# A change to a kernel

A Trainium2 kernel in Tile. Each change is traced through the code before it is run; then its result is given, and at the end why.

## The inputs

From the reference program:

~~~python
D_MODEL = 1024
BATCH = 1
SEQ = 512
DEPTH = 1
N_BRANCHES = 4
BRANCH_WIDTH = D_MODEL // N_BRANCHES
LRU_CONV = 4
LRU_BLOCKS = 8
LRU_BLOCK = BRANCH_WIDTH // LRU_BLOCKS
LRU_C = 8.0
POOL_WINDOWS = (2, 4, 8, 16)
POOL_GROUP = BRANCH_WIDTH // len(POOL_WINDOWS)
HGRN_HEADS = 4
HGRN_DK = BRANCH_WIDTH // HGRN_HEADS
HGRN_DV = BRANCH_WIDTH // HGRN_HEADS
HGRN_CHUNK = 64
SCONV_WIDTH = 3
D_FF = 4 * D_MODEL
N_MIX_SLOTS = 10
IN_WIDTH = N_MIX_SLOTS * BRANCH_WIDTH + N_BRANCHES * D_MODEL
EPS = 1e-6
kernel_name = "hybrid_gated_mixer_trunk"
_drawn_inputs = setup_inputs
def setup_inputs(seed: int = 0) -> dict:
    key = jax.random.key(seed)
    ks = jax.random.split(key, 24)
    f32 = jnp.float32
    W = BRANCH_WIDTH
    def nrm(k, shape, scale):
        return jax.random.normal(k, shape, f32) * scale
    def gain(k, shape):
        return 1.0 + 0.05 * jax.random.normal(k, shape, f32)
    u = jax.random.uniform(ks[12], (DEPTH, W), f32, minval=0.9, maxval=0.999)
    s = u ** (1.0 / LRU_C)
    lam = jnp.log(s) - jnp.log1p(-s)
    return {
        "x": jax.random.normal(ks[0], (BATCH, SEQ, D_MODEL), f32),
        "norm_mix_pre": gain(ks[1], (DEPTH, D_MODEL)),
        "norm_mix_post": gain(ks[2], (DEPTH, D_MODEL)),
        "norm_mlp_pre": gain(ks[3], (DEPTH, D_MODEL)),
        "norm_mlp_post": gain(ks[4], (DEPTH, D_MODEL)),
        "w_in": nrm(ks[5], (DEPTH, D_MODEL, IN_WIDTH), D_MODEL ** -0.5),
        "lru_conv_w": nrm(ks[6], (DEPTH, LRU_CONV, W), LRU_CONV ** -0.5),
        "lru_conv_b": nrm(ks[7], (DEPTH, W), 0.02),
        "lru_w_a": nrm(ks[8], (DEPTH, LRU_BLOCKS, LRU_BLOCK, LRU_BLOCK), LRU_BLOCK ** -0.5),
        "lru_b_a": nrm(ks[9], (DEPTH, W), 0.02),
        "lru_w_x": nrm(ks[10], (DEPTH, LRU_BLOCKS, LRU_BLOCK, LRU_BLOCK), LRU_BLOCK ** -0.5),
        "lru_b_x": nrm(ks[11], (DEPTH, W), 0.02),
        "lru_lambda": lam,
        "pool_w": nrm(ks[13], (DEPTH, len(POOL_WINDOWS), POOL_GROUP, POOL_GROUP), POOL_GROUP ** -0.5),
        "pool_scale": 1.0 + 0.1 * jax.random.normal(ks[14], (DEPTH, W), f32),
        "hgrn_lower_bound": nrm(ks[15], (DEPTH, W), 0.5),
        "hgrn_norm": gain(ks[16], (DEPTH, HGRN_DV)),
        "sconv_w": nrm(ks[17], (DEPTH, SCONV_WIDTH, W), SCONV_WIDTH ** -0.5),
        "w_branch": nrm(ks[18], (DEPTH, N_BRANCHES, W, D_MODEL), W ** -0.5),
        "w_out": nrm(ks[19], (DEPTH, D_MODEL, D_MODEL), D_MODEL ** -0.5),
        "w_up": nrm(ks[20], (DEPTH, D_MODEL, D_FF), D_MODEL ** -0.5),
        "w_down": nrm(ks[21], (DEPTH, D_FF, D_MODEL), D_FF ** -0.5),
    }
def setup_inputs(seed=0):
    import zlib
    import numpy as np
    out = dict(_drawn_inputs(seed))
    spreads = {}
    factors = {'lru_b_a': 64.0, 'lru_b_x': 57.647, 'hgrn_norm': 3.186, 'lru_conv_b': 2.958}
    for name, (base, spread) in spreads.items():
        noise = np.random.default_rng([zlib.crc32(name.encode()), seed]).standard_normal(out[name].shape)
        drawn = base * np.exp(spread * noise) if base else spread * noise
        out[name] = jnp.asarray(drawn.astype(out[name].dtype))
    for name, factor in factors.items():
        out[name] = (out[name] * factor).astype(out[name].dtype)
    return out
~~~

## The kernel

This version passes the check below. Parts that the changes do not touch are left out, as marked.

~~~python
import math
from contextlib import ExitStack
import concourse.bass as bass
import concourse.tile as tile
from concourse import mybir
from concourse._compat import with_exitstack
F32 = mybir.dt.float32
F32R = mybir.dt.float32r
I32 = mybir.dt.int32
U8 = mybir.dt.uint8
AF = mybir.ActivationFunctionType
ALU = mybir.AluOpType
P = 128
T = 512
D = 1024
NK = D // P
NT = T // P
F = 4096
W = 256
EPS = 1e-6
CONV = 4
SCONV = 3
LRU_C = 8.0
WINS = (2, 4, 8, 16)
PAD = 16
TP = T + PAD
SLOT = {n: i for i, n in enumerate(
    ["a_x", "a_gate", "p_x", "c_q", "c_f", "c_i", "c_g", "s_b", "s_c", "s_x"])}
SLOT_ORDER = ["s_c", "s_x", "s_b", "p_x", "c_f", "c_q", "c_i", "c_g", "a_x", "a_gate"]
GATE_ORDER = [3, 1, 0, 2]
LEVELS = (1, 2, 4, 8, 16, 32, 64)
MASKED = (1, 2, 4, 8, 16)
GF = 4
NG = F // (GF * P)
PAR = {}
_o = 0
for _n, _w in (("gmix", 8), ("convw", 8), ("convb", 2), ("ba", 2), ("bx", 2), ("lam", 2),
               ("pscale", 2), ("lb", 2), ("hnorm", 1), ("sconv", 6), ("invw", 2), ("corr", 32)):
    PAR[_n] = (_o, _w)
    _o += _w
NPAR = _o
@with_exitstack
def tile_hybrid_trunk(ctx: ExitStack, tc: tile.TileContext, xT, xn, wts, par, bd, cst, msk, gains, out):
    nc = tc.nc
    act, dve, pool, pe = nc.scalar, nc.vector, nc.gpsimd, nc.tensor
    cp = ctx.enter_context(tc.tile_pool(name="cp", bufs=1))
    up = ctx.enter_context(tc.tile_pool(name="up", bufs=4))
    yp = ctx.enter_context(tc.tile_pool(name="yp", bufs=8))
    ap_ = ctx.enter_context(tc.tile_pool(name="ap", bufs=4))
    tp = ctx.enter_context(tc.tile_pool(name="tp", bufs=10))
    sp = ctx.enter_context(tc.tile_pool(name="sp", bufs=3))
    rp = ctx.enter_context(tc.tile_pool(name="rp", bufs=4))
    wp = ctx.enter_context(tc.tile_pool(name="wp", bufs=6))
    mp = ctx.enter_context(tc.tile_pool(name="mp", bufs=4, space=bass.MemoryType.PSUM))
    qp = ctx.enter_context(tc.tile_pool(name="qp", bufs=4, space=bass.MemoryType.PSUM))
    npool = ctx.enter_context(tc.tile_pool(name="np", bufs=2))
    cnt = [0]
    def nm(s):
        cnt[0] += 1
        return f"{s}_{cnt[0]}"
    def t_tile():
        return tp.tile([P, 2 * TP], F32, tag="t", name=nm("t"))
    def t_full():
        return t_tile()[:, : 2 * T].rearrange("p (c t) -> p c t", c=2)
    def t_pad():
        return t_tile().rearrange("p (c t) -> p c t", c=2)
    def s_tile(n=T):
        return sp.tile([P, T], F32, tag="s", name=nm("s"))[:, :n]
    def mm_bank():
        return mp.tile([P, T], F32, tag="mm", name=nm("mm"))
    def sm_bank():
        return qp.tile([P, T], F32, tag="sm", name=nm("sm"))
    def y_pair(shape):
        r = []
        for s in ("hi", "lo"):
            r.append(yp.tile([P, 2 * T], F32R, tag="y", name=nm("y" + s)))
        return r
    par_s = cp.tile([P, NPAR], F32, name="par_s")
    ident = cp.tile([P, P], F32, name="ident")
    ones = cp.tile([P, P], F32, name="ones")
    bd_s = cp.tile([P, 6, P], F32, name="bd_s")
    msk_s = cp.tile([P, 6, P], U8, name="msk_s")
    rstd_bc = cp.tile([P, T], F32, name="rstd_bc")
    sbd = cp.tile([P, 3, 2, P], F32, name="sbd")
    rst4 = cp.tile([P, NT], F32, name="rst4")
    mv4 = cp.tile([P, NT], F32, name="mv4")
    def prm(n, i=0, w=1):
        o, _ = PAR[n]
        return par_s[:, o + i : o + i + w]
    xt = []
    for hf in range(2):
        for kq in range(2):
            xt.append(ap_.tile([P, 4, 256], F32, tag="acc", name=nm("xt")))
# ... lines 94 to 96 left out
        raw = {}
        hl = {}
    NU = wts.shape[0]
    def load(n):
        while Wt.n_load < min(n, NU):
            i = Wt.n_load
            r = rp.tile([P, D], F32, tag="raw", name=nm("raw"))
            if i == 0:
                for q in range(2):
                    nc.sync.dma_start(r[:, q * 512 : (q + 1) * 512], wts[i, :, q * 512 : (q + 1) * 512])
            else:
                nc.sync.dma_start(r, wts[i])
            Wt.raw[i] = r
            Wt.n_load += 1
    def split(hi, lo, src):
        act.activation(hi, src, AF.Copy)
        dve.tensor_tensor(lo, src, hi.bitcast(F32), ALU.subtract)
    def prep(n):
        while Wt.n_prep < min(n, NU):
            i = Wt.n_prep
            load(i + 1)
            r = Wt.raw.pop(i)
            hi = wp.tile([P, D], F32R, tag="whi", name=nm("whi"))
            lo = wp.tile([P, D], F32R, tag="wlo", name=nm("wlo"))
            step = 512 if i == 0 else D
            for o in range(0, D, step):
                split(hi[:, o : o + step], lo[:, o : o + step], r[:, o : o + step])
            Wt.hl[i] = (hi, lo)
            Wt.n_prep += 1
            load(i + 4)
    use = [0]
    AHEAD = 4
    def unit():
        i = use[0]
        use[0] += 1
        prep(i + AHEAD)
        return Wt.hl.pop(i)
    def mm3(ps, lh, ll, rh, rl, first, last):
        pe.matmul(ps, lh, rh, start=first, stop=False)
        pe.matmul(ps, lh, rl, start=False, stop=False)
        pe.matmul(ps, ll, rh, start=False, stop=last)
    def newton(y, v, shape_n):
        sh = [P, shape_n]
        i1 = npool.tile(sh, I32, tag="ni", name=nm("ni"))
        h = npool.tile(sh, F32, tag="nh", name=nm("nh"))
        t = npool.tile(sh, F32, tag="nt", name=nm("nt"))
        dve.tensor_scalar(i1, v.bitcast(I32), 1, None, ALU.logical_shift_right)
        dve.tensor_scalar(y.bitcast(I32), i1, -1, 0x5F3759DF, ALU.mult, ALU.add)
        dve.tensor_scalar(h, v, -0.5, None, ALU.mult)
        for _ in range(3):
            dve.tensor_tensor(t, y, y, ALU.mult)
            dve.tensor_tensor(t, t, h, ALU.mult)
            dve.scalar_tensor_tensor(y, t, 1.5, y, ALU.add, ALU.mult)
    load(1)
    for i, (hf, kq) in enumerate(((0, 0), (0, 1), (1, 0), (1, 1))):
        eng = nc.scalar
        if i == 0:
            for q in range(2):
                eng.dma_start(xt[i][:, 2 * q : 2 * q + 2], xT[hf, kq, :, 2 * q : 2 * q + 2])
        else:
            eng.dma_start(xt[i], xT[hf, kq])
        if i == 0:
            nc.gpsimd.dma_start(par_s, par)
    load(3)
    nc.gpsimd.dma_start(ident, cst[0])
    xns = []
    for t in range(NT):
        xs = t_tile()[:, :D]
        nc.gpsimd.dma_start(xs, xn[t])
        xns.append(xs)
    nc.gpsimd.dma_start(bd_s, bd)
    msk_f = t_tile()[:, : 6 * P].rearrange("p (m t) -> p m t", m=6)
    nc.gpsimd.dma_start(msk_f, msk)
    pool.tensor_copy(msk_s, msk_f)
    pool.memset(ones, 1.0)
    pool.memset(sbd, 0.0)
    uh = [up.tile([P, 4, T], F32R, tag="u", name=nm("uh")) for _ in range(2)]
    ul = [up.tile([P, 4, T], F32R, tag="u", name=nm("ul")) for _ in range(2)]
    def U(lst, k, a=0, b=T):
        return lst[k // 4][:, k % 4, a:b]
    def xsplit(hf, k):
        src = xt[2 * hf + k // 4][:, k % 4, :]
        a, b = hf * 256, hf * 256 + 256
        g = prm("gmix", k)
        act.activation(U(uh, k, a, b), src, AF.Copy, scale=g)
        dve.scalar_tensor_tensor(U(ul, k, a, b), src, g, U(uh, k, a, b).bitcast(F32), ALU.mult, ALU.subtract)
    prep(1)
    for k in range(4):
        xsplit(0, k)
    prep(2)
    for k in range(4, 8):
        xsplit(0, k)
    prep(4)
    ssq = cp.tile([P, NT], F32, name="ssq")
    def do_rstd():
        for t in range(NT):
            dmp = t_tile()[:, :D]
            act.activation(dmp, xns[t], AF.Square, accum_out=ssq[:, t : t + 1])
        dve.tensor_scalar(mv4, ssq, 1.0 / D, EPS, ALU.mult, ALU.add)
        newton(rst4, mv4, NT)
        dg = s_tile().rearrange("p (c t) -> p c t", c=NT)
        for t in range(NT):
            dve.tensor_scalar(dg[:, t], ident, rst4[:, t : t + 1], None, ALU.mult)
        ps = sm_bank()
        pe.matmul(ps, ones, dg.rearrange("p c t -> p (c t)"), start=True, stop=True)
        dve.tensor_copy(rstd_bc, ps)
    banks = {}
    def first_slots():
        us = [[None, None], [None, None]]
        for hf in range(2):
            a, b = hf * 256, hf * 256 + 256
            for s in range(2):
                for c in range(2):
                    if hf == 0:
                        banks[s, c] = mm_bank()
                for h in range(2):
                    if hf == 0:
                        us[s][h] = unit()
                    wh, wl = us[s][h]
                    for kk in range(4):
                        k = 4 * h + kk
                        for c in range(2):
                            o = kk * W + c * P
                            mm3(banks[s, c][:, a:b], wh[:, o : o + P], wl[:, o : o + P],
                                U(uh, k, a, b), U(ul, k, a, b), k == 0, k == NK - 1)
                if hf == 0:
                    for k in range(4 * s, 4 * s + 4):
                        xsplit(1, k)
                    if s == 1:
                        do_rstd()
        return [[banks[s, c] for c in range(2)] for s in range(2)]
    def slot_mm():
        bs = [mm_bank(), mm_bank()]
        for h in range(2):
            wh, wl = unit()
            for kk in range(4):
                k = 4 * h + kk
                for c in range(2):
                    o = kk * W + c * P
                    mm3(bs[c], wh[:, o : o + P], wl[:, o : o + P], U(uh, k), U(ul, k), k == 0, k == NK - 1)
        return bs
    def evac(dst, ps):
        dve.tensor_tensor(dst, ps, rstd_bc, ALU.mult)
    def emit_y(y):
        hi, lo = y_pair(None)
        split(hi, lo, y.rearrange("p c t -> p (c t)"))
        return (hi.rearrange("p (c t) -> p c t", c=2), lo.rearrange("p (c t) -> p c t", c=2))
    ys = {}
    b0, b1 = first_slots()
    cx = t_pad()
    sx = t_full()
    for c in range(2):
        evac(cx[:, c, PAD:], b0[c])
        dve.memset(cx[:, c, :PAD], 0.0)
        evac(sx[:, c], b1[c])
    for c in range(2):
        dve.tensor_tensor(cx[:, c, PAD:], cx[:, c, PAD:], sx[:, c], ALU.mult)
    bs = slot_mm()
    sb = t_full()
    for c in range(2):
        evac(sb[:, c], bs[c])
    cv = t_full()
    for c in range(2):
        for j in range(SCONV):
            src = cx[:, c, PAD - (SCONV - 1) + j : PAD - (SCONV - 1) + j + T]
            wj = prm("sconv", 2 * j + c)
            if j == 0:
                dve.tensor_scalar(cv[:, c], src, wj, None, ALU.mult)
            else:
                dve.scalar_tensor_tensor(cv[:, c], src, wj, cv[:, c], ALU.mult, ALU.add)
    dve.tensor_tensor(cv, cv, sb, ALU.mult)
    ys[3] = emit_y(cv)
    bs = slot_mm()
# ... lines 270 to 281 left out
    o, _ = PAR["corr"]
# ... lines 283 to 285 left out
        dve.scalar_tensor_tensor(w2[:, c, PAD:], w2[:, c, PAD:], prm("invw", c), px[:, c, PAD:],
                                 ALU.mult, ALU.subtract)
    hi, lo = y_pair(None)
    for c in range(2):
        ps = sm_bank()
        pe.matmul(ps, bd_s[:, 4 + c], w2[:, c, PAD:], start=True, stop=True)
        act.activation(hi[:, c * T : (c + 1) * T], ps, AF.Copy, scale=prm("pscale", c))
        dve.scalar_tensor_tensor(lo[:, c * T : (c + 1) * T], ps, prm("pscale", c),
                                 hi[:, c * T : (c + 1) * T].bitcast(F32), ALU.mult, ALU.subtract)
    ys[1] = (hi.rearrange("p (c t) -> p c t", c=2), lo.rearrange("p (c t) -> p c t", c=2))
    lbt = cp.tile([P, 8], F32, name="lbt")
    dve.tensor_tensor(lbt[:, 0:2], prm("lb", 0, 2), prm("lb", 0, 2), ALU.subtract)
# ... lines 298 to 301 left out
    lb = lbt[:, 6:8]
    omlb = lbt[:, 0:2]
    dve.tensor_scalar(omlb, lb, -1.0, 1.0, ALU.mult, ALU.add)
    spt = cp.tile([P, 16], F32, name="spt")
# ... lines 306 to 314 left out
    NS = 10
# ... lines 316 to 323 left out
    bs = slot_mm()
    f = t_full()
    kk_ = t_full()
# ... lines 327 to 333 left out
    bs = slot_mm()
# ... lines 335 to 352 left out
    bs = slot_mm()
# ... lines 354 to 359 left out
    bs = slot_mm()
    ax = t_pad()
    for c in range(2):
        dve.memset(ax[:, c, :PAD], 0.0)
        evac(ax[:, c, PAD:], bs[c])
    bs = slot_mm()
    ag = t_full()
    for c in range(2):
        evac(ag[:, c], bs[c])
    ysA = y_pair(None)
    sTt = [yp.tile([P, 2 * T], F32, tag="y", name=nm("sT")) for _ in range(2)]
    sT = [sTt[h // 2][:, (h % 2) * T : (h % 2) * T + T].rearrange("s (c t) -> s c t", c=NT) for h in range(4)]
    for x_ in sTt:
        pool.memset(x_, 0.0)
    lru_state = {}
    def lru_steps():
        st = lru_state
        xc = t_full()
        r = t_full()
        i_ = t_full()
        for c in range(2):
# ... lines 381 to 409 left out
        act.activation(r, r, AF.Sqrt, scale=-1.0)
# ... lines 411 to 415 left out
        act.activation(g3, g3, AF.Tanh, scale=math.sqrt(2.0 / math.pi))
# ... lines 417 to 422 left out
        dve.scalar_tensor_tensor(ag, ag, 0.5, r, ALU.mult, ALU.mult)
        hi, lo = ysA
        split(hi, lo, ag.rearrange("p c t -> p (c t)"))
        ys[0] = (hi.rearrange("p (c t) -> p c t", c=2), lo.rearrange("p (c t) -> p c t", c=2))
        yield
    def heads():
        return [(h, h // 2, 64 * (h % 2)) for h in range(4)]
    def hgrn_steps():
        def scores(blk):
            bk = [sm_bank() for _ in range(4)]
            for c in range(NT):
                cs = slice(c * P, c * P + P)
                for h, ct, o in heads():
                    pe.matmul(bk[h][:, cs], kk_[o : o + 64, ct, cs], q[o : o + 64, ct, cs],
                              start=True, stop=True)
            return bk
        def merge(bk, B):
            for h, ct, o in heads():
                pv = bk[h].rearrange("s (c t) -> s c t", c=NT)
                if B == 64:
                    dve.tensor_copy(sT[h][0:64, :, 64:128], pv[0:64, :, 64:128])
                elif B == 32:
                    for s0 in (0, 64):
                        dve.tensor_copy(sT[h][s0 : s0 + 32, :, s0 + 32 : s0 + 64],
                                        pv[s0 : s0 + 32, :, s0 + 32 : s0 + 64])
                else:
                    m = msk_s[:, (0 if B == 0 else 1 + MASKED.index(B))]
                    dve.copy_predicated(sT[h], m.unsqueeze(1).to_broadcast([P, NT, P]), pv)
        bk = scores(0)
        yield
        merge(bk, 0)
        dve.tensor_tensor(q, q, f, ALU.mult)
        fc = f.rearrange("p c t -> p (c t)")
        fp = t_tile()
        off = 0
        for B in LEVELS:
            yield
            bk = scores(B)
            yield
            merge(bk, B)
# ... lines 463 to 501 left out
        ob = [sm_bank(), sm_bank()]
        for c in range(NT):
            for ct in range(2):
                b = ob[c // 2]
                co = (c % 2) * W + ct * P
                for e in range(2):
                    h = 2 * ct + e
                    dst = b[:, co + 64 * e : co + 64 * e + 64]
                    if c > 0:
                        pe.matmul(dst, q[:, ct, c * P : c * P + P], sbd[:, c - 1, ct, 64 * e : 64 * e + 64],
                                  start=True, stop=False)
                    pe.matmul(dst, sT[h][:, c], v[:, c, h * 64 : h * 64 + 64], start=(c == 0), stop=True)
            if c % 2 == 1:
                yield
        sq = t_tile()[:, :D]
        for j in range(2):
            act.activation(sq[:, j * T : j * T + T], ob[j], AF.Square)
        yield
        ms = cp.tile([P, 16], F32, name="ms")
        rs = cp.tile([P, 16], F32, name="rs")
        dve.tensor_reduce(ms, sq.rearrange("p (g e) -> p g e", e=64), mybir.AxisListType.X, ALU.add)
        dve.tensor_scalar(ms, ms, 1.0 / 64, EPS, ALU.mult, ALU.add)
        newton(rs, ms, 16)
        on = sq
        for j in range(2):
            dve.tensor_tensor(on[:, j * T : j * T + T].rearrange("p (g e) -> p g e", e=64),
                              ob[j].rearrange("p (g e) -> p g e", e=64),
                              rs[:, 8 * j : 8 * j + 8].unsqueeze(2).to_broadcast([P, 8, 64]), ALU.mult)
        yield
        tb = [sm_bank(), sm_bank()]
        for c in range(NT):
            for ct in range(2):
                pe.transpose(tb[ct][:, c * P : c * P + P], on[:, c * W + ct * P : c * W + ct * P + P], ident)
        yield
        for ct in range(2):
            dve.scalar_tensor_tensor(sg[:, ct], tb[ct], prm("hnorm"), sg[:, ct], ALU.mult, ALU.mult)
        ys[2] = emit_y(sg)
        yield
    def drain(*gens):
        for g in gens:
            for _ in g:
                pass
    lru = lru_steps()
    hg = hgrn_steps()
    def step(g):
        next(g, None)
    acc = [ap_.tile([P, 2, T], F32, tag="acc", name=nm("acc")) for _ in range(4)]
    def accv(d):
        return acc[d // 2][:, d % 2]
# ... lines 551 to 557 left out
        for dh in range(2):
# ... lines 559 to 589 left out
    gbc = []
# ... lines 591 to 594 left out
    h1 = []
    for t in range(NT):
        xs = t_tile()[:, :D]
        nc.gpsimd.dma_start(xs, xn[t])
        h1.append(xs)
    def M(i, k, t):
        return merged[k // 2][i][:, (k % 2) * T + t * P : (k % 2) * T + t * P + P]
    e0 = [mm_bank() for _ in range(NT)]
    for ku in range(4):
        wh, wl = unit()
        for kk in range(2):
# ... lines 606 to 611 left out
    for i in range(2):
        u2h[i] = up.tile([P, 4, T], F32R, tag="u", name=nm("u2h"))
        u2l[i] = up.tile([P, 4, T], F32R, tag="u", name=nm("u2l"))
    wu = [unit() for _ in range(4)]
    stat = cp.tile([P, 8, 8], F32, name="stat")
    def row_rstd(parts, t, j):
        m = stat[:, t, j : j + 1]
        if len(parts) == 2:
            dve.tensor_tensor(m, parts[0], parts[1], ALU.add)
            src = m
        else:
            src = parts[0]
        dve.tensor_scalar(m, src, 1.0 / D, EPS, ALU.mult, ALU.add)
        r = stat[:, t, j + 1 : j + 2]
        newton(r, m, 1)
        return r
    for t in range(NT):
        e1 = sm_bank()
        for k in range(NK):
            wh, wl = wu[k // 2]
            cs = slice((k % 2) * T, (k % 2) * T + T)
            mm3(e1, M(0, k, t), M(1, k, t), wh[:, cs], wl[:, cs], k == 0, k == NK - 1)
        sq = t_tile()[:, :D]
        act.activation(sq[:, :T], e0[t], AF.Square, accum_out=stat[:, t, 0:1])
        act.activation(sq[:, T:], e1, AF.Square, accum_out=stat[:, t, 1:2])
        r = row_rstd((stat[:, t, 0:1], stat[:, t, 1:2]), t, 2)
        dve.scalar_tensor_tensor(sq[:, :T], e0[t], r, gbc[0][:, :T], ALU.mult, ALU.mult)
        dve.scalar_tensor_tensor(sq[:, T:], e1, r, gbc[0][:, T:], ALU.mult, ALU.mult)
        dve.tensor_tensor(h1[t], h1[t], sq, ALU.add)
        act.activation(sq, h1[t], AF.Square, accum_out=stat[:, t, 4:5])
        r = row_rstd((stat[:, t, 4:5],), t, 5)
        dve.scalar_tensor_tensor(sq, h1[t], r, gbc[1], ALU.mult, ALU.mult)
        for j in range(2):
            tb = mm_bank()
            for kk in range(4):
                pe.transpose(tb[:, kk * P : kk * P + P], sq[:, (4 * j + kk) * P : (4 * j + kk) * P + P], ident)
            tv = tb.rearrange("p (k t) -> p k t", k=4)
            split(u2h[j][:, :, t * P : t * P + P], u2l[j][:, :, t * P : t * P + P], tv)
    def up_group(halves):
        us = []
        bks = []
        hh = yp.tile([P, 2, T], F32R, tag="y", name=nm("hh")), yp.tile([P, 2, T], F32R, tag="y", name=nm("hh"))
        hl = yp.tile([P, 2, T], F32R, tag="y", name=nm("hl")), yp.tile([P, 2, T], F32R, tag="y", name=nm("hl"))
        rng = ((0, 256), (256, 512)) if halves else ((0, T),)
        for a, b in rng:
            for s in range(2):
                if a == 0:
                    bks.append([mm_bank(), mm_bank()])
                for h in range(2):
                    if a == 0:
                        us.append(unit())
                    wh, wl = us[2 * s + h]
                    for kk in range(4):
                        k = 4 * h + kk
                        for c in range(2):
                            o = kk * W + c * P
                            mm3(bks[s][c][:, a:b], wh[:, o : o + P], wl[:, o : o + P],
                                U(u2h, k, a, b), U(u2l, k, a, b), k == 0, k == NK - 1)
                if b == T:
                    for c in range(2):
                        rl = s_tile()
                        act.activation(rl, bks[s][c], AF.Relu)
                        dve.tensor_tensor(rl, rl, rl, ALU.mult)
                        split(hh[s][:, c], hl[s][:, c], rl)
        return hh, hl
    macc = [ap_.tile([P, D], F32, tag="acc", name=nm("macc")) for _ in range(NT)]
    def down_group(g, hid):
        hh, hl = hid
        us = [unit() for _ in range(GF)]
        last = g == NG - 1
        for t in range(NT):
            for dh in range(2):
                ps = sm_bank()
                cs = slice(dh * T, dh * T + T)
                for j in range(GF):
                    wh, wl = us[j]
                    mm3(ps, hh[j // 2][:, j % 2, t * P : t * P + P], hl[j // 2][:, j % 2, t * P : t * P + P],
                        wh[:, cs], wl[:, cs], j == 0, j == GF - 1)
                if g == 0:
                    act.activation(macc[t][:, cs], ps, AF.Copy)
                else:
                    dve.tensor_tensor(macc[t][:, cs], macc[t][:, cs], ps, ALU.add)
                if last:
                    dm = s_tile()
                    act.activation(dm, macc[t][:, cs], AF.Square, accum_out=stat[:, 4 + t, dh : dh + 1])
            if last:
                r = row_rstd((stat[:, 4 + t, 0:1], stat[:, 4 + t, 1:2]), 4 + t, 2)
                for dh in range(2):
                    cs = slice(dh * T, dh * T + T)
                    dve.scalar_tensor_tensor(macc[t][:, cs], macc[t][:, cs], r, gbc[2][:, cs], ALU.mult, ALU.mult)
                    dve.tensor_tensor(macc[t][:, cs], macc[t][:, cs], h1[t][:, cs], ALU.add)
                    nc.sync.dma_start(out[t * P : t * P + P, cs], macc[t][:, cs])
    hid = up_group(True)
    for g in range(1, NG):
        nh = up_group(False)
# ... lines 707 to 709 left out
def _layout(inp):
    import numpy as np
    a = {k: np.asarray(v) for k, v in inp.items()}
    f4 = np.float32
    x = a["x"][0]
    xt = x.T.reshape(2, 4, P, 2, 256).transpose(3, 0, 2, 1, 4)
    xn = x.reshape(NT, P, D)
    wi = a["w_in"][0].reshape(2, 4, P, 26, W)
    wb = a["w_branch"][0].reshape(4, 2, P, 2, T)
    wo = a["w_out"][0].reshape(4, 2, P, 2, T)
    wu = a["w_up"][0].reshape(2, 4, P, 16, W)
    wd = a["w_down"][0].reshape(32, P, D)
    units = []
    def slot(w, s):
        for h in range(2):
            units.append(w[h, :, :, s].transpose(1, 0, 2).reshape(P, D))
# ... lines 726 to 728 left out
        for dh in range(2):
# ... lines 730 to 735 left out
    def upg(g):
        for s in range(2):
            slot(wu, 2 * g + s)
# ... lines 739 to 744 left out
    wts = np.stack(units)
    def cols(v):
        return v.reshape(-1, 2, P).transpose(2, 0, 1).reshape(P, -1)
    win = np.repeat(np.array(WINS), 64)
    pos = np.arange(1, PAD + 1)
    corr = (win[:, None] / np.minimum(pos[None, :], win[:, None])).astype(f4)
    par = np.concatenate([
        a["norm_mix_pre"][0].reshape(8, P).T,
        cols(a["lru_conv_w"][0]), cols(a["lru_conv_b"]), cols(a["lru_b_a"]), cols(a["lru_b_x"]),
        cols(a["lru_lambda"]), cols(a["pool_scale"]), cols(a["hgrn_lower_bound"]),
        np.concatenate([a["hgrn_norm"][0], a["hgrn_norm"][0]])[:, None],
        cols(a["sconv_w"][0]),
        cols((1.0 / win).astype(f4)),
        corr.reshape(2, P, PAD).transpose(1, 0, 2).reshape(P, 2 * PAD),
    ], axis=1)
    def blocks(w):
        n, b = w.shape[0], w.shape[1]
        o = np.zeros((2, P, P), f4)
        for i in range(n):
            c, r = divmod(i * b, P)
            o[c, r : r + b, r : r + b] = w[i]
        return o
    bd = np.concatenate([blocks(a["lru_w_a"][0]), blocks(a["lru_w_x"][0]), blocks(a["pool_w"][0])]).transpose(1, 0, 2)
    s, t = np.arange(P)[:, None], np.arange(P)[None, :]
    msk = [s == t] + [((t // B) % 2 == 1) & (s // B == t // B - 1) for B in MASKED]
    msk = np.stack(msk).transpose(1, 0, 2).astype(f4)
    cst = np.eye(P, dtype=f4)[None]
    gains = np.concatenate([a["norm_mix_post"], a["norm_mlp_pre"], a["norm_mlp_post"]])
    return [xt, xn, wts, par, bd, cst, msk, gains]
def kernel(**inputs):
    import numpy as _np
# ... lines 776 to 782 left out
    for name, a in zip(names, _layout(inputs)):
        a = _np.ascontiguousarray(a)
        arrays[f"in_{name}_dram"] = a
        args.append(nc.dram_tensor(f"in_{name}_dram", a.shape, _mybir.dt.from_np(a.dtype), kind="ExternalInput").ap())
    args.append(nc.dram_tensor("out_0_dram", (T, D), _mybir.dt.float32, kind="ExternalOutput").ap())
# ... lines 788 to 792 left out
~~~

## The check

Each version is built for the chip and then run in the instruction-level simulator with its race detector on. The run must end, and the outputs must be finite and agree with the reference within bounds. A version can fail by a data race, a semaphore race, a deadlock, NaN or inf, wrong values, a read of memory that it has not written, or a refusal by the build. The simulator fills memory that was never written with NaN and refuses most reads of bytes that still belong to an earlier tile. Tile gives a tile its slot at its first write; tiles of one tag take their slots in the order in which the code first writes them, while other ready work may be reordered; a deadlock over slots is found when the kernel is built. The race detector takes semaphore waits and drains, with what follows from them, as order. Queue order serves between TensorE's matmuls and transposes, except in the row-tile case below; on another engine it does not order a compute instruction's write after an earlier compute instruction's read, whatever the distance. It also counts as data races, when nothing orders them, two engines on one PSUM bank and 32-partition quadrant, reads included; two matmuls from different row tiles of one tiling mode into one bank and quadrant; and two Pool instructions in which different Q7 cores both read or both write the same 16 partitions, the cores being counted from each operand's start partition. A wait on an engine's compute instruction covers its earlier compute instructions. Most reads of SBUF or PSUM bytes last written under another tensor's name are refused, padding included.

## Change 1, to the kernel above

~~~diff
--- before.py
+++ after.py
@@ -35,7 +35,7 @@
 PAR = {}
 _o = 0
 for _n, _w in (("gmix", 8), ("convw", 8), ("convb", 2), ("ba", 2), ("bx", 2), ("lam", 2),
-               ("pscale", 2), ("lb", 2), ("hnorm", 1), ("sconv", 6), ("invw", 2), ("corr", 32)):
+               ("pscale", 2), ("lb", 2), ("hnorm", 1), ("sconv", 6), ("invw", 2), ("corr", 32), ("bo", 2)):
     PAR[_n] = (_o, _w)
     _o += _w
 NPAR = _o
@@ -47,9 +47,9 @@
     up = ctx.enter_context(tc.tile_pool(name="up", bufs=4))
     yp = ctx.enter_context(tc.tile_pool(name="yp", bufs=8))
     ap_ = ctx.enter_context(tc.tile_pool(name="ap", bufs=4))
-    tp = ctx.enter_context(tc.tile_pool(name="tp", bufs=10))
+    tp = ctx.enter_context(tc.tile_pool(name="tp", bufs=11))
     sp = ctx.enter_context(tc.tile_pool(name="sp", bufs=3))
-    rp = ctx.enter_context(tc.tile_pool(name="rp", bufs=4))
+    rp = ctx.enter_context(tc.tile_pool(name="rp", bufs=3))
     wp = ctx.enter_context(tc.tile_pool(name="wp", bufs=6))
     mp = ctx.enter_context(tc.tile_pool(name="mp", bufs=4, space=bass.MemoryType.PSUM))
     qp = ctx.enter_context(tc.tile_pool(name="qp", bufs=4, space=bass.MemoryType.PSUM))
@@ -79,7 +79,7 @@
     ident = cp.tile([P, P], F32, name="ident")
     ones = cp.tile([P, P], F32, name="ones")
     bd_s = cp.tile([P, 6, P], F32, name="bd_s")
-    msk_s = cp.tile([P, 6, P], U8, name="msk_s")
+    msk_s = cp.tile([P, len(MASKED), 2 * NT, 64], U8, name="msk_s")
     rstd_bc = cp.tile([P, T], F32, name="rstd_bc")
     sbd = cp.tile([P, 3, 2, P], F32, name="sbd")
     rst4 = cp.tile([P, NT], F32, name="rst4")
@@ -87,25 +87,25 @@
     def prm(n, i=0, w=1):
         o, _ = PAR[n]
         return par_s[:, o + i : o + i + w]
-    xt = []
-    for hf in range(2):
-        for kq in range(2):
-            xt.append(ap_.tile([P, 4, 256], F32, tag="acc", name=nm("xt")))
+    xt = [ap_.tile([P, 2, T], F32, tag="acc", name=nm("xt")) for _ in range(4)]
     class Wt:
         n_load = 0
         n_prep = 0
         raw = {}
         hl = {}
     NU = wts.shape[0]
+    LOADCUT = {0: ((0, 256), (256, 512), (512, D))}
+    xfirst = [0, 1, 2]
+    def xload(k):
+        nc.sync.dma_start(xt[k // 2][:, k % 2], xT[k])
     def load(n):
         while Wt.n_load < min(n, NU):
             i = Wt.n_load
             r = rp.tile([P, D], F32, tag="raw", name=nm("raw"))
-            if i == 0:
-                for q in range(2):
-                    nc.sync.dma_start(r[:, q * 512 : (q + 1) * 512], wts[i, :, q * 512 : (q + 1) * 512])
-            else:
-                nc.sync.dma_start(r, wts[i])
+            for o, e in LOADCUT.get(i, ((0, D),)):
+                nc.sync.dma_start(r[:, o:e], wts[i, :, o:e])
+                if i == 0 and xfirst:
+                    xload(xfirst.pop(0))
             Wt.raw[i] = r
             Wt.n_load += 1
     def split(hi, lo, src):
@@ -118,18 +118,20 @@
             r = Wt.raw.pop(i)
             hi = wp.tile([P, D], F32R, tag="whi", name=nm("whi"))
             lo = wp.tile([P, D], F32R, tag="wlo", name=nm("wlo"))
-            step = 512 if i == 0 else D
-            for o in range(0, D, step):
-                split(hi[:, o : o + step], lo[:, o : o + step], r[:, o : o + step])
+            for o, e in LOADCUT.get(i, ((0, D),)):
+                split(hi[:, o:e], lo[:, o:e], r[:, o:e])
+                if i == 0:
+                    xsplit(xorder.pop(0))
             Wt.hl[i] = (hi, lo)
             Wt.n_prep += 1
-            load(i + 4)
+            load(i + 3)
     use = [0]
-    AHEAD = 4
+    ahead = [4]
+    WARM = 16
     def unit():
         i = use[0]
         use[0] += 1
-        prep(i + AHEAD)
+        prep(i + ahead[0])
         return Wt.hl.pop(i)
     def mm3(ps, lh, ll, rh, rl, first, last):
         pe.matmul(ps, lh, rh, start=first, stop=False)
@@ -144,49 +146,56 @@
         dve.tensor_scalar(y.bitcast(I32), i1, -1, 0x5F3759DF, ALU.mult, ALU.add)
         dve.tensor_scalar(h, v, -0.5, None, ALU.mult)
         for _ in range(3):
-            dve.tensor_tensor(t, y, y, ALU.mult)
-            dve.tensor_tensor(t, t, h, ALU.mult)
+            if shape_n == 1:
+                dve.scalar_tensor_tensor(t, y, h, y, ALU.mult, ALU.mult)
+            else:
+                dve.tensor_tensor(t, y, y, ALU.mult)
+                dve.tensor_tensor(t, t, h, ALU.mult)
             dve.scalar_tensor_tensor(y, t, 1.5, y, ALU.add, ALU.mult)
-    load(1)
-    for i, (hf, kq) in enumerate(((0, 0), (0, 1), (1, 0), (1, 1))):
-        eng = nc.scalar
-        if i == 0:
-            for q in range(2):
-                eng.dma_start(xt[i][:, 2 * q : 2 * q + 2], xT[hf, kq, :, 2 * q : 2 * q + 2])
-        else:
-            eng.dma_start(xt[i], xT[hf, kq])
-        if i == 0:
-            nc.gpsimd.dma_start(par_s, par)
-    load(3)
-    nc.gpsimd.dma_start(ident, cst[0])
-    xns = []
-    for t in range(NT):
-        xs = t_tile()[:, :D]
-        nc.gpsimd.dma_start(xs, xn[t])
-        xns.append(xs)
-    nc.gpsimd.dma_start(bd_s, bd)
-    msk_f = t_tile()[:, : 6 * P].rearrange("p (m t) -> p m t", m=6)
-    nc.gpsimd.dma_start(msk_f, msk)
-    pool.tensor_copy(msk_s, msk_f)
-    pool.memset(ones, 1.0)
-    pool.memset(sbd, 0.0)
     uh = [up.tile([P, 4, T], F32R, tag="u", name=nm("uh")) for _ in range(2)]
     ul = [up.tile([P, 4, T], F32R, tag="u", name=nm("ul")) for _ in range(2)]
     def U(lst, k, a=0, b=T):
         return lst[k // 4][:, k % 4, a:b]
-    def xsplit(hf, k):
-        src = xt[2 * hf + k // 4][:, k % 4, :]
-        a, b = hf * 256, hf * 256 + 256
+    xorder = [0, 1, 2]
+    def xsplit(k):
+        src = xt[k // 2][:, k % 2]
         g = prm("gmix", k)
-        act.activation(U(uh, k, a, b), src, AF.Copy, scale=g)
-        dve.scalar_tensor_tensor(U(ul, k, a, b), src, g, U(uh, k, a, b).bitcast(F32), ALU.mult, ALU.subtract)
+        if k == 0:
+            dve.tensor_scalar(U(uh, k), src, g, None, ALU.mult)
+        else:
+            act.activation(U(uh, k), src, AF.Copy, scale=g)
+        dve.scalar_tensor_tensor(U(ul, k), src, g, U(uh, k).bitcast(F32), ALU.mult, ALU.subtract)
+    dve.memset(ones, 1.0)
+    wrm = cp.tile([P, 1], F32, name="wrm")
+    act.activation(wrm, ones[:, :1], AF.Sigmoid)
+    nc.scalar.dma_start(par_s, par)
+    load(1)
+    wb = sm_bank()
+    for i in range(WARM):
+        pe.matmul(wb[:, :P], ones, ones, start=True, stop=True)
+    xload(3)
+    load(2)
+    for k in range(4, NK):
+        xload(k)
+    load(3)
     prep(1)
-    for k in range(4):
-        xsplit(0, k)
+    xsplit(3)
     prep(2)
-    for k in range(4, 8):
-        xsplit(0, k)
-    prep(4)
+    for k in range(4, NK):
+        xsplit(k)
+    xns = []
+    def late_loads():
+        for t in range(NT):
+            xs = t_tile()[:, :D]
+            nc.sync.dma_start(xs, xn[t])
+            xns.append(xs)
+        nc.sync.dma_start(ident, cst[0])
+        nc.sync.dma_start(bd_s, bd)
+        msk_f = s_tile(len(MASKED) * 64).rearrange("p (m t) -> p m t", t=64)
+        nc.sync.dma_start(msk_f, msk)
+        for j in range(2 * NT):
+            pool.tensor_copy(msk_s[:, :, j], msk_f)
+        pool.memset(sbd, 0.0)
     ssq = cp.tile([P, NT], F32, name="ssq")
     def do_rstd():
         for t in range(NT):
@@ -197,36 +206,13 @@
         dg = s_tile().rearrange("p (c t) -> p c t", c=NT)
         for t in range(NT):
             dve.tensor_scalar(dg[:, t], ident, rst4[:, t : t + 1], None, ALU.mult)
+        return dg
+    def bc_rstd(dg):
         ps = sm_bank()
         pe.matmul(ps, ones, dg.rearrange("p c t -> p (c t)"), start=True, stop=True)
         dve.tensor_copy(rstd_bc, ps)
-    banks = {}
-    def first_slots():
-        us = [[None, None], [None, None]]
-        for hf in range(2):
-            a, b = hf * 256, hf * 256 + 256
-            for s in range(2):
-                for c in range(2):
-                    if hf == 0:
-                        banks[s, c] = mm_bank()
-                for h in range(2):
-                    if hf == 0:
-                        us[s][h] = unit()
-                    wh, wl = us[s][h]
-                    for kk in range(4):
-                        k = 4 * h + kk
-                        for c in range(2):
-                            o = kk * W + c * P
-                            mm3(banks[s, c][:, a:b], wh[:, o : o + P], wl[:, o : o + P],
-                                U(uh, k, a, b), U(ul, k, a, b), k == 0, k == NK - 1)
-                if hf == 0:
-                    for k in range(4 * s, 4 * s + 4):
-                        xsplit(1, k)
-                    if s == 1:
-                        do_rstd()
-        return [[banks[s, c] for c in range(2)] for s in range(2)]
-    def slot_mm():
-        bs = [mm_bank(), mm_bank()]
+    def slot_mm(bank=mm_bank):
+        bs = [bank(), bank()]
         for h in range(2):
             wh, wl = unit()
             for kk in range(4):
@@ -242,7 +228,12 @@
         split(hi, lo, y.rearrange("p c t -> p (c t)"))
         return (hi.rearrange("p (c t) -> p c t", c=2), lo.rearrange("p (c t) -> p c t", c=2))
     ys = {}
-    b0, b1 = first_slots()
+    b0 = slot_mm()
+    late_loads()
+    b1 = slot_mm()
+    dg = do_rstd()
+    b2 = slot_mm(sm_bank)
+    bc_rstd(dg)
     cx = t_pad()
     sx = t_full()
     for c in range(2):
@@ -251,10 +242,9 @@
         evac(sx[:, c], b1[c])
     for c in range(2):
         dve.tensor_tensor(cx[:, c, PAD:], cx[:, c, PAD:], sx[:, c], ALU.mult)
-    bs = slot_mm()
     sb = t_full()
     for c in range(2):
-        evac(sb[:, c], bs[c])
+        evac(sb[:, c], b2[c])
     cv = t_full()
     for c in range(2):
         for j in range(SCONV):
@@ -368,7 +358,7 @@
         evac(ag[:, c], bs[c])
     ysA = y_pair(None)
     sTt = [yp.tile([P, 2 * T], F32, tag="y", name=nm("sT")) for _ in range(2)]
-    sT = [sTt[h // 2][:, (h % 2) * T : (h % 2) * T + T].rearrange("s (c t) -> s c t", c=NT) for h in range(4)]
+    sT = [sTt[h % 2][:, (h // 2) * T : (h // 2) * T + T].rearrange("s (c t) -> s c t", c=NT) for h in range(4)]
     for x_ in sTt:
         pool.memset(x_, 0.0)
     lru_state = {}
@@ -428,29 +418,45 @@
     def heads():
         return [(h, h // 2, 64 * (h % 2)) for h in range(4)]
     def hgrn_steps():
-        def scores(blk):
-            bk = [sm_bank() for _ in range(4)]
+        def scores(B):
+            bk = [sm_bank() for _ in range(2)]
             for c in range(NT):
                 cs = slice(c * P, c * P + P)
                 for h, ct, o in heads():
-                    pe.matmul(bk[h][:, cs], kk_[o : o + 64, ct, cs], q[o : o + 64, ct, cs],
+                    qo = q[o : o + 64, ct, cs].rearrange("k (n e b) -> k n e b", e=2, b=B)[:, :, 1]
+                    dst = bk[h % 2][:, (ct * NT + c) * 64 : (ct * NT + c) * 64 + 64]
+                    pe.matmul(dst.rearrange("s (n b) -> s n b", b=B), kk_[o : o + 64, ct, cs], qo,
                               start=True, stop=True)
             return bk
         def merge(bk, B):
-            for h, ct, o in heads():
-                pv = bk[h].rearrange("s (c t) -> s c t", c=NT)
+            for e in range(2):
                 if B == 64:
-                    dve.tensor_copy(sT[h][0:64, :, 64:128], pv[0:64, :, 64:128])
+                    dve.tensor_copy(sTt[e].rearrange("s (g t) -> s g t", t=P)[0:64, :, 64:128],
+                                    bk[e].rearrange("s (g t) -> s g t", t=64)[0:64])
                 elif B == 32:
                     for s0 in (0, 64):
-                        dve.tensor_copy(sT[h][s0 : s0 + 32, :, s0 + 32 : s0 + 64],
-                                        pv[s0 : s0 + 32, :, s0 + 32 : s0 + 64])
+                        dve.tensor_copy(
+                            sTt[e].rearrange("s (g t) -> s g t", t=P)[s0 : s0 + 32, :, s0 + 32 : s0 + 64],
+                            bk[e].rearrange("s (g t) -> s g t", t=64)[s0 : s0 + 32, :, s0 // 2 : s0 // 2 + 32])
                 else:
-                    m = msk_s[:, (0 if B == 0 else 1 + MASKED.index(B))]
-                    dve.copy_predicated(sT[h], m.unsqueeze(1).to_broadcast([P, NT, P]), pv)
-        bk = scores(0)
-        yield
-        merge(bk, 0)
+                    m = msk_s[:, MASKED.index(B)].rearrange("s g t -> s (g t)")
+                    dve.copy_predicated(sTt[e].rearrange("s (n e b) -> s n e b", e=2, b=B)[:, :, 1],
+                                        m.rearrange("s (n b) -> s n b", b=B),
+                                        bk[e].rearrange("s (n b) -> s n b", b=B))
+        qk = t_full()
+        dve.tensor_tensor(qk, q, kk_, ALU.mult)
+        db = sm_bank()[:, : 4 * NT]
+        for c in range(NT):
+            for ct in range(2):
+                pe.matmul(db[:, 4 * c + 2 * ct : 4 * c + 2 * ct + 2], qk[:, ct, c * P : c * P + P],
+                          prm("bo", 0, 2), start=True, stop=True)
+        yield
+        ds_ = cp.tile([P, 4 * NT], F32, name="ds_")
+        dve.tensor_copy(ds_, db)
+        vd = qk.rearrange("p c t -> p (c t)")
+        dve.tensor_tensor(vd.rearrange("p (g e) -> p g e", e=64),
+                          v.rearrange("p c (h e) -> p (c h) e", e=64),
+                          ds_.unsqueeze(2).to_broadcast([P, 16, 64]), ALU.mult)
         dve.tensor_tensor(q, q, f, ALU.mult)
         fc = f.rearrange("p c t -> p (c t)")
         fp = t_tile()
@@ -515,7 +521,8 @@
                 yield
         sq = t_tile()[:, :D]
         for j in range(2):
-            act.activation(sq[:, j * T : j * T + T], ob[j], AF.Square)
+            dve.tensor_tensor(vd[:, j * T : j * T + T], ob[j], vd[:, j * T : j * T + T], ALU.add)
+        act.activation(sq, vd, AF.Square)
         yield
         ms = cp.tile([P, 16], F32, name="ms")
         rs = cp.tile([P, 16], F32, name="rs")
@@ -523,10 +530,8 @@
         dve.tensor_scalar(ms, ms, 1.0 / 64, EPS, ALU.mult, ALU.add)
         newton(rs, ms, 16)
         on = sq
-        for j in range(2):
-            dve.tensor_tensor(on[:, j * T : j * T + T].rearrange("p (g e) -> p g e", e=64),
-                              ob[j].rearrange("p (g e) -> p g e", e=64),
-                              rs[:, 8 * j : 8 * j + 8].unsqueeze(2).to_broadcast([P, 8, 64]), ALU.mult)
+        dve.tensor_tensor(on.rearrange("p (g e) -> p g e", e=64), vd.rearrange("p (g e) -> p g e", e=64),
+                          rs.unsqueeze(2).to_broadcast([P, 16, 64]), ALU.mult)
         yield
         tb = [sm_bank(), sm_bank()]
         for c in range(NT):
@@ -625,28 +630,42 @@
         r = stat[:, t, j + 1 : j + 2]
         newton(r, m, 1)
         return r
-    for t in range(NT):
-        e1 = sm_bank()
+    e1 = [None] * NT
+    u2 = [None] * NT
+    def out_mm(t):
+        e1[t] = sm_bank()
         for k in range(NK):
             wh, wl = wu[k // 2]
             cs = slice((k % 2) * T, (k % 2) * T + T)
-            mm3(e1, M(0, k, t), M(1, k, t), wh[:, cs], wl[:, cs], k == 0, k == NK - 1)
-        sq = t_tile()[:, :D]
-        act.activation(sq[:, :T], e0[t], AF.Square, accum_out=stat[:, t, 0:1])
-        act.activation(sq[:, T:], e1, AF.Square, accum_out=stat[:, t, 1:2])
+            mm3(e1[t], M(0, k, t), M(1, k, t), wh[:, cs], wl[:, cs], k == 0, k == NK - 1)
+    def chain0(t):
+        u2[t] = t_tile()[:, :D]
+        dm = s_tile()
+        act.activation(dm, e0[t], AF.Square, accum_out=stat[:, t, 0:1])
+        dve.tensor_tensor(u2[t][:, :T], e0[t], gbc[0][:, :T], ALU.mult)
+    def chain(t):
+        sq = u2[t]
+        act.activation(sq[:, T:], e1[t], AF.Square, accum_out=stat[:, t, 1:2])
+        dve.tensor_tensor(sq[:, T:], e1[t], gbc[0][:, T:], ALU.mult)
         r = row_rstd((stat[:, t, 0:1], stat[:, t, 1:2]), t, 2)
-        dve.scalar_tensor_tensor(sq[:, :T], e0[t], r, gbc[0][:, :T], ALU.mult, ALU.mult)
-        dve.scalar_tensor_tensor(sq[:, T:], e1, r, gbc[0][:, T:], ALU.mult, ALU.mult)
-        dve.tensor_tensor(h1[t], h1[t], sq, ALU.add)
+        dve.scalar_tensor_tensor(h1[t], sq, r, h1[t], ALU.mult, ALU.add)
         act.activation(sq, h1[t], AF.Square, accum_out=stat[:, t, 4:5])
         r = row_rstd((stat[:, t, 4:5],), t, 5)
         dve.scalar_tensor_tensor(sq, h1[t], r, gbc[1], ALU.mult, ALU.mult)
+    def trans(t, bank):
         for j in range(2):
-            tb = mm_bank()
+            tb = bank()
             for kk in range(4):
-                pe.transpose(tb[:, kk * P : kk * P + P], sq[:, (4 * j + kk) * P : (4 * j + kk) * P + P], ident)
+                pe.transpose(tb[:, kk * P : kk * P + P], u2[t][:, (4 * j + kk) * P : (4 * j + kk) * P + P], ident)
             tv = tb.rearrange("p (k t) -> p k t", k=4)
             split(u2h[j][:, :, t * P : t * P + P], u2l[j][:, :, t * P : t * P + P], tv)
+    for t in range(NT):
+        chain0(t)
+    for t in range(NT):
+        out_mm(t)
+        chain(t)
+    trans(0, mm_bank)
+    trans(1, mm_bank)
     def up_group(halves):
         us = []
         bks = []
@@ -654,6 +673,9 @@
         hl = yp.tile([P, 2, T], F32R, tag="y", name=nm("hl")), yp.tile([P, 2, T], F32R, tag="y", name=nm("hl"))
         rng = ((0, 256), (256, 512)) if halves else ((0, T),)
         for a, b in rng:
+            if a > 0:
+                trans(2, sm_bank)
+                trans(3, sm_bank)
             for s in range(2):
                 if a == 0:
                     bks.append([mm_bank(), mm_bank()])
@@ -680,28 +702,41 @@
         us = [unit() for _ in range(GF)]
         last = g == NG - 1
         for t in range(NT):
-            for dh in range(2):
-                ps = sm_bank()
-                cs = slice(dh * T, dh * T + T)
+            pieces = ((0, T), (T, 2 * T))
+            if last and t == NT - 1:
+                pieces = ((0, T), (T, T + 256), (T + 256, 2 * T))
+            for pi, (a, b) in enumerate(pieces):
+                ps = sm_bank()[:, : b - a]
                 for j in range(GF):
                     wh, wl = us[j]
                     mm3(ps, hh[j // 2][:, j % 2, t * P : t * P + P], hl[j // 2][:, j % 2, t * P : t * P + P],
-                        wh[:, cs], wl[:, cs], j == 0, j == GF - 1)
+                        wh[:, a:b], wl[:, a:b], j == 0, j == GF - 1)
+                m = macc[t][:, a:b]
                 if g == 0:
-                    act.activation(macc[t][:, cs], ps, AF.Copy)
-                else:
-                    dve.tensor_tensor(macc[t][:, cs], macc[t][:, cs], ps, ALU.add)
+                    act.activation(m, ps, AF.Copy)
+                    continue
+                dve.tensor_tensor(m, m, ps, ALU.add)
                 if last:
-                    dm = s_tile()
-                    act.activation(dm, macc[t][:, cs], AF.Square, accum_out=stat[:, 4 + t, dh : dh + 1])
+                    dm = s_tile(b - a)
+                    act.activation(dm, m, AF.Square, accum_out=stat[:, 4 + t, pi : pi + 1])
+                    dve.tensor_tensor(m, m, gbc[2][:, a:b], ALU.mult)
+                    tot = stat[:, 4 + t, 4:5]
+                    one = stat[:, 4 + t, pi : pi + 1]
+                    if pi == 0:
+                        dve.tensor_scalar(tot, one, 1.0 / D, EPS, ALU.mult, ALU.add)
+                    else:
+                        dve.scalar_tensor_tensor(tot, one, 1.0 / D, tot, ALU.mult, ALU.add)
             if last:
-                r = row_rstd((stat[:, 4 + t, 0:1], stat[:, 4 + t, 1:2]), 4 + t, 2)
+                r = stat[:, 4 + t, 5:6]
+                newton(r, stat[:, 4 + t, 4:5], 1)
                 for dh in range(2):
                     cs = slice(dh * T, dh * T + T)
-                    dve.scalar_tensor_tensor(macc[t][:, cs], macc[t][:, cs], r, gbc[2][:, cs], ALU.mult, ALU.mult)
-                    dve.tensor_tensor(macc[t][:, cs], macc[t][:, cs], h1[t][:, cs], ALU.add)
-                    nc.sync.dma_start(out[t * P : t * P + P, cs], macc[t][:, cs])
+                    dve.scalar_tensor_tensor(macc[t][:, cs], macc[t][:, cs], r, h1[t][:, cs], ALU.mult, ALU.add)
+                    eng = nc.sync if dh == 0 else nc.scalar
+                    eng.dma_start(out[t * P : t * P + P, cs], macc[t][:, cs])
+    ahead[0] = 2
     hid = up_group(True)
+    ahead[0] = 4
     for g in range(1, NG):
         nh = up_group(False)
         down_group(g - 1, hid)
@@ -712,7 +747,7 @@
     a = {k: np.asarray(v) for k, v in inp.items()}
     f4 = np.float32
     x = a["x"][0]
-    xt = x.T.reshape(2, 4, P, 2, 256).transpose(3, 0, 2, 1, 4)
+    xt = x.T.reshape(NK, P, T)
     xn = x.reshape(NT, P, D)
     wi = a["w_in"][0].reshape(2, 4, P, 26, W)
     wb = a["w_branch"][0].reshape(4, 2, P, 2, T)
@@ -756,6 +791,7 @@
         cols(a["sconv_w"][0]),
         cols((1.0 / win).astype(f4)),
         corr.reshape(2, P, PAD).transpose(1, 0, 2).reshape(P, 2 * PAD),
+        (np.arange(P)[:, None] // 64 == np.arange(2)[None, :]).astype(f4),
     ], axis=1)
     def blocks(w):
         n, b = w.shape[0], w.shape[1]
@@ -765,8 +801,11 @@
             o[c, r : r + b, r : r + b] = w[i]
         return o
     bd = np.concatenate([blocks(a["lru_w_a"][0]), blocks(a["lru_w_x"][0]), blocks(a["pool_w"][0])]).transpose(1, 0, 2)
-    s, t = np.arange(P)[:, None], np.arange(P)[None, :]
-    msk = [s == t] + [((t // B) % 2 == 1) & (s // B == t // B - 1) for B in MASKED]
+    s = np.arange(P)[:, None]
+    msk = []
+    for B in MASKED:
+        odd = np.arange(P)[(np.arange(P) // B) % 2 == 1][None, :]
+        msk.append(s // B == odd // B - 1)
     msk = np.stack(msk).transpose(1, 0, 2).astype(f4)
     cst = np.eye(P, dtype=f4)[None]
     gains = np.concatenate([a["norm_mix_post"], a["norm_mlp_pre"], a["norm_mlp_post"]])
~~~

### Trace

1. Hunks in order.
- PAR gains "bo" (2 columns); `_layout` appends them.
- `tp` 10→11 slots, `rp` 4→3.
- `msk_s` becomes [P,5,8,64] U8.
- `xt` becomes 4×[P,2,T], tag "acc"; unit 0 loads in three cuts with `xload`.
- `prep` splits per cut, calls `xsplit`, uses `load(i + 3)` and `ahead`.
- `newton` fuses for `shape_n == 1`.
- Prologue: `ones` on DVE, `wrm`, warm matmuls in "sm", `late_loads`.
- `do_rstd`/`bc_rstd`; `first_slots` removed; `b2` in "sm".
- `sT` remapped; `scores` uses 2 banks; new `qk`, `db`, `ds_`, `vd`.
- Output projection becomes `chain0`, `out_mm`, `chain`, `trans`.
- `up_group` holds `trans(2/3)`; `down_group` works in pieces; layouts change.

2. SBUF per partition. `tp` adds 2·528·4 = 4224 B, `rp` drops 4096 B, `msk_s` goes 768→2560 B, and `ds_`, `wrm`, "bo" add about 100 B. Net growth is near 2 KiB. Sum: up 32768, yp 32768, ap 16384, tp 46464, sp 6144, rp 12288, wp 49152 = 195968. The printed `cp` tiles add about 11200 B, giving about 207200 against about 208 KiB. The allocation of `gbc` is left out, so the total cannot be formed. Three separate 4096 B tiles would not have fitted the passing version either (about 205000 + 12288 = 217300), so `gbc` sits in pools already counted. The margin is about 5.7 KiB.

3. Prologue writers. `load(1)` writes `xt` for k=0,1,2, then `xload(3)` and 4..7 follow. `prep(1)` runs `xsplit` 0,1,2 (three cuts, three pops); 3 and 4..7 follow. All eight columns of `uh`/`ul` exist before `slot_mm`. `ones` is written before `wrm` and the warm matmuls. `ident` is written in `late_loads`, which precedes `do_rstd`. `x.T.reshape(NK, P, T)` puts feature 128k+p at `xT[k]`, matching `prm("gmix", k)`. For k=0, DVE writes F32R through `tensor_scalar`; DVE already writes F32R for `lo`. Whether its rounding matches ScalarE's, the Trainium skill does not say; `ul` subtracts whatever `uh` holds.

4. Can "raw" or "whi" slots cycle? In `prep` at i, raw i is split, then `load(i + 3)` loads up to i+2: three live, three slots. `late_loads` on the sync queue needs four "t" slots and one "s" slot, all free. In `slot_mm`, `unit()` i preps up to i+3 after the matmuls of i−1 are written: at most five live of six. At `wu = [unit() for _ in range(4)]` (units n..n+3), preps reach n+6, seven units against six slots. The split of n+6 needs unit n released, which happens at `out_mm(3)`. That split is written before `chain0` and `chain`. `out_mm` reads only `merged` and units n..n+3, and needs four "sm" banks last used in the mixer. So TensorE reaches `out_mm(3)` without any ScalarE or DVE work written after the split, and no cycle forms.

5. `up_group(True)` with `ahead[0] = 2`: units m..m+3 with m=n+4 are held across both halves. Preps reach m+4, five live, which fits. With `ahead[0] = 4` again, `unit()` m+4 preps up to m+7 after the matmuls on m..m+3. `down_group` holds four units and preps seven; the seventh needs the first unit, released at t=3. The matmuls up to there need "sm" banks freed by evacuations written later, which is ready work that Tile may reorder. The first-write order within "whi" stays consistent. The new pieces add one bank only at last, t=3, where `min(n, NU)` ends prepping.

6. PSUM slots in the prologue. "mm": b0 and b1 take four. "sm": `wb`, b2 (two) and `ps` in `bc_rstd` take four. `evac` needs `rstd_bc`, whose bank is the fourth, so it is free.
Later, "mm": `e0` (four) is released by `chain0`; `trans(0/1)` reuse those banks and release them after their splits; `bks` takes four. "sm": `e1` is released by `chain`, and `trans(2/3)` reuse those banks. The first half reads tokens 0..255, written by `trans(0/1)`; the second half reads 256..511 after `trans(2/3)`. A second-half `start` clears bits only after the first-half group has finished.

7. "t" slots. All four `u2` and four `h1` are live, eight, plus `gbc` if it uses "t" (left out): at most eleven, equal to the new `bufs=11`. In HGRN, `qk` adds one long-lived tile and the pool adds one slot.

8. Row tiles in `scores`. `o = 64 * (h % 2)` and the bank is `bk[h % 2]`. Heads 0 and 2 (rows 0–63) go to bank 0, heads 1 and 3 (rows 64–127) to bank 1, so one live bank sees one row tile. Columns: `(ct*4 + c)*64`, from 0 to 448+64=512, full coverage. On rotation, a reused bank waits for its DVE reader, which itself waited on the earlier matmuls. The Trainium skill, "PSUM — Partial Sum Buffer", says a first matmul clears bits and not data, so eight single matmuls per bank keep their values.

9. Does `merge` land correctly? Destination group g in `sTt[e]` is (h//2)·4+c, equal to the source's ct·4+c. For B=64, the odd half is tokens 64..127, rows 0:64. For B=32, source columns 0:32 are tokens 32..63 and 32:64 are tokens 96..127: s0=0 reads 0:32 and s0=64 reads 32:64, both right. For B=1, n=512 and destination index 2n+1 = 128g+2j+1; the mask `odd[j]`=2j+1 requires s=2j. For B=16, 128 divides by 32, so blocks never straddle groups. The three views have equal shapes and start at partition 0, with one PSUM input.

10. Pool copies. `pool.tensor_copy(msk_s[:, :, j], msk_f)` starts at partition 0 on both operands, so each core keeps its own 16 partitions. Eight j values fill the tile. `msk` is [128,5,64], and `s_tile(320)` matches.

11. Diagonal term. `qk = q*kk_` is written before `q*f`, where level 0 stood. The matmul with `qk` stationary contracts over the channel partitions against "bo", giving column 4c+2ct+e = 4c+h. `vd` uses g=(c h), the same index. `ob[j]` column (c%2)·256+ct·128+64e equals c·256+h·64 overall. The `sT` diagonal stays zero from the memset. The rearranges imply `v` is [P,4,256]; its definition, and any later in-place scaling of it, are left out. The `vd` product reads `v` at the start. Overwriting `qk` follows its matmul reads by tile dependency.

12. Norm algebra. `chain` forms (e·g)·r + h1, as before. In `sq[:, T:]`, the ScalarE write is followed by the DVE overwrite, which is tracked. `chain0` has ScalarE and DVE both read `e0[t]`; Tile serialises same-bank pairs of two engines within one tensor. Fused Newton gives (y·h)·y with `h` [P,1]. In `down_group`, pieces write `stat` columns 0..2, `tot` is 4 and `r` is 5, with no overlap. Square reads `m` before the gain multiply. For g=0, `continue` applies and NG=8, so it is not last.

13. Forecast. No certain fault shows in the printed lines. The riskiest new access is the shared score bank, closed by `bk[h % 2]` matching `64 * (h % 2)`. Residual risks are the slot counts for "t" and SBUF space that depend on left-out lines, and the strided matmul and predicated-copy views at build. A pass is expected.

Verdict before the run: it passes the check (chance of passing: 66 in 100).

### Result

The version passed the check.

## Why change 1 passed

A near version deadlocked:

~~~text
DeadlockException: Deadlock detected!
Tile t_159_1109 (needed by I-1141, InstActivation from kernel.py::388) is waiting for a slot of tag 't' of pool 'tp' (bufs=10); all of that tag's slots are held by t_101_711, t_102_714, t_119_891, t_130_962, t_139_1029, t_157_1107, t_158_1108, t_160_1118, t_89_635, t_90_636.
Tile s_304_2121 (needed by I-2122, InstTensorTensor from kernel.py::225) is waiting for a slot of tag 's' of pool 'sp' (bufs=3); all of that tag's slots are held by s_288_2029, s_292_2043, s_301_2110.
[cut]
~~~

From that version to this one (the hunks that bear on the fault; 6 others are left out):

~~~diff
--- before.py
+++ after.py
@@ -48,7 +48,7 @@
     yp = ctx.enter_context(tc.tile_pool(name="yp", bufs=8))
     ap_ = ctx.enter_context(tc.tile_pool(name="ap", bufs=4))
-    tp = ctx.enter_context(tc.tile_pool(name="tp", bufs=10))
+    tp = ctx.enter_context(tc.tile_pool(name="tp", bufs=11))
     sp = ctx.enter_context(tc.tile_pool(name="sp", bufs=3))
-    rp = ctx.enter_context(tc.tile_pool(name="rp", bufs=4))
+    rp = ctx.enter_context(tc.tile_pool(name="rp", bufs=3))
     wp = ctx.enter_context(tc.tile_pool(name="wp", bufs=6))
     mp = ctx.enter_context(tc.tile_pool(name="mp", bufs=4, space=bass.MemoryType.PSUM))
~~~

The tightest place is the "t" tag of `tp`. The change adds `qk = t_full()`, reuses it as `vd`, and last reads it in the multiply into `on`, so it holds a slot through nearly all of `hgrn_steps`. The kernel before the change took the diagonal through `scores(0)` and had no such tile, so ten slots sufficed.

`bufs=11` pays for it. The extra 4224 B per partition is nearly offset by `rp` going from 4 to 3 slots (4096 B).

The near version kept `bufs=10`. Its message lists ten holders, with t_159_1109 waiting. Likely t_157_1107, t_158_1108 and t_159_1109 are `xc`, `r` and `i_` of `lru_steps`, and t_160_1118 is `qk`; the message does not name them.

The rule comes from the check and the message: a tile takes its slot at its first write, and tiles of one tag are first written in code order. `vd` is released only after `sq` is written. `sq` is a "t" tile, likely written after `i_`, so it queues behind the stalled tile and a cycle forms. The "s" wait is likely downstream, since `sp` has `bufs=3` in both versions. `bufs=11` as the only edit: not run. The pass settles nothing about the chip.

The trace in hindsight. Step 7 decided it: `qk` adds a tile, `tp` adds a slot. For HGRN it compared increments without counting holders, and step 13 ranked the score bank above it.

Step 2 is false. "About 11200 B" for `cp` recounts to 12656 B. The total "about 207200" is 208624, or 209008 with the omitted `np` pool (384 B). The margin "about 5.7 KiB" is at most about 3800 B, before padding and any tile of the left-out lines. The "about 205000" for the version before the change recounts to 207012 B with `np`, so its sum is 219300, not 217300; that comparison still holds.

Steps 2 and 7 guessed where `gbc` lives, step 11 assumed the left-out `v`, and step 5 leaned on reordering.

The pass settles, for build and simulator, the SBUF fit, the "t" and "whi" slot counts, and the strided matmul and predicated-copy views.

To carry over. When a change adds a tile to a shared tag and keeps it live across interleaved generator steps, count that tag's live tiles up to the new tile's last read against `bufs`. Include tiles whose first write must happen before that read.
